# A change to a kernel

A Trainium2 kernel in raw Bass. Each change is traced through the code before it is run; then its result is given, and at the end why.

## The inputs

From the reference program:

~~~python
D_MODEL = 1024
BATCH = 1
SEQ = 1024
DEPTH = 2
DEC_BATCH = 8
DEC_SEQ = 1
PAST_LEN = 512
PAGE_SIZE = 128
N_A = DEPTH // 2
N_B = DEPTH - N_A
N_HEADS = 16
HEAD_DIM = D_MODEL // N_HEADS
CONV_W = 3
D_FF = -(-8 * D_MODEL // (3 * 256)) * 256
Q_BLOCK = 128
ALPHA = (2 * DEPTH) ** 0.25
BETA = (8 * DEPTH) ** -0.25
LN_EPS = 1e-5
ATTN_SCALE = HEAD_DIM ** -0.5
FORGET_BIAS = 3.0
kernel_name = "yoco_shortconv_fox_decoder_step"
_drawn_inputs = setup_inputs
def setup_inputs(seed: int = 0) -> dict:
    key = jax.random.key(seed)
    ks = jax.random.split(key, 20)
    n_pages = PAST_LEN // PAGE_SIZE
    n_used = DEC_BATCH * n_pages
    n_pool = (5 * n_used + 3) // 4
    def nrm(k, shape, s):
        return jax.random.normal(k, shape, jnp.float32) * s
    page_table = jax.random.permutation(ks[0], n_pool)[:n_used].reshape(DEC_BATCH, n_pages).astype(jnp.int32)
    d_inv = D_MODEL ** -0.5
    return {
        "x_prompt": nrm(ks[1], (BATCH, SEQ, D_MODEL), 1.0),
        "x_sample": nrm(ks[2], (DEC_BATCH, DEC_SEQ, D_MODEL), 1.0),
        "cache_k": nrm(ks[3], (n_pool, PAGE_SIZE, N_HEADS, HEAD_DIM), 1.0),
        "cache_v": nrm(ks[4], (n_pool, PAGE_SIZE, N_HEADS, HEAD_DIM), 1.0),
        "cache_logf": jax.nn.log_sigmoid(FORGET_BIAS + nrm(ks[5], (n_pool, PAGE_SIZE, N_HEADS), 1.0)),
        "state_conv": nrm(ks[6], (N_A, DEC_BATCH, CONV_W - 1, D_MODEL), 1.0),
        "page_table": page_table,
        "a_w_in": nrm(ks[7], (N_A, D_MODEL, 3 * D_MODEL), d_inv),
        "a_conv_w": nrm(ks[8], (N_A, CONV_W, D_MODEL), CONV_W ** -0.5),
        "a_w_out": nrm(ks[9], (N_A, D_MODEL, D_MODEL), BETA * d_inv),
        "b_w_q": nrm(ks[10], (N_B, D_MODEL, D_MODEL), d_inv),
        "b_w_o": nrm(ks[11], (N_B, D_MODEL, D_MODEL), BETA * d_inv),
        "kv_w": nrm(ks[12], (D_MODEL, 2 * D_MODEL), d_inv),
        "f_w": nrm(ks[13], (D_MODEL, N_HEADS), d_inv),
        "f_b": FORGET_BIAS + nrm(ks[14], (N_HEADS,), 0.1),
        "ffn_w_gu": nrm(ks[15], (DEPTH, D_MODEL, 2 * D_FF), d_inv),
        "ffn_w_down": nrm(ks[16], (DEPTH, D_FF, D_MODEL), BETA * D_FF ** -0.5),
        "ln_g": 1.0 + nrm(ks[17], (DEPTH, 2, D_MODEL), 0.02),
        "ln_b": nrm(ks[18], (DEPTH, 2, D_MODEL), 0.02),
    }
def setup_inputs(seed=0):
    import zlib
    import numpy as np
    out = dict(_drawn_inputs(seed))
    spreads = {}
    factors = {'cache_logf': 3.489}
    for name, (base, spread) in spreads.items():
        noise = np.random.default_rng([zlib.crc32(name.encode()), seed]).standard_normal(out[name].shape)
        drawn = base * np.exp(spread * noise) if base else spread * noise
        out[name] = __import__('jax').numpy.asarray(drawn.astype(out[name].dtype))
    for name, factor in factors.items():
        out[name] = (out[name] * factor).astype(out[name].dtype)
    return out
~~~

## The kernel

This version passes the check below. Parts that the changes do not touch are left out, as marked.

~~~python
from contextlib import ExitStack
import numpy as np
import concourse.bass as bass
from concourse import mybir
from concourse.alu_op_type import AluOpType as ALU
F32 = mybir.dt.float32
F32R = mybir.dt.float32r
BF16 = mybir.dt.bfloat16
I32 = mybir.dt.int32
ACT = mybir.ActivationFunctionType
AX = mybir.AxisListType.X
P = 128
D = 1024
KB = D // P
TP = 1024
NS = 8
T = TP + NS
NCH = 3
CH = T // NCH
TB = TP // P
H = 16
DH = 64
# ... lines 23 to 33 left out
WR = 3
WCOLS = KB * P
# ... lines 36 to 50 left out
CUT = 5
# ... lines 52 to 74 left out
HALF = T // 2
HC = HALF // 2
KH = KB // 2
WQ = KH * P
NP = 2 * LAST
MULTS = 7
# ... lines 81 to 92 stand in the diff
               "formed": (GATED + FORMED) * LAST, "gate": 4 * LAST, "tsum": 5 + NCH, "phigh": 4 + FG, "plow": 4 + FG, "whole": 1 + NCH}
ALONE = (0, KB - 1)
IN_BANKS = ((0, 1, 2), (2, 7, 3))
PART = (1, 2, 0)
IN_PAIRS = 3 * (KB // 2 - 1)
TURN_BANK = (3, 4, 5, 6, 7, 1, 2, 3, 4, 5, 6, 7, 3, 4, 5, 6, 7)
# ... lines 99 to 104 left out
IN_COUNTS = {"wsum": 4 * IN_PAIRS, "whigh": MULTS * IN_PAIRS, "wlow": MULTS * IN_PAIRS, "made": 2 * MULTS * IN_PAIRS,
             "saved": 6 * IN_PAIRS, "formed": 8 * IN_PAIRS, "gate": 2 * (IN_PAIRS // 3), "tsum": 4, "phigh": 8, "plow": 8,
             "whole": 2 * (IN_PAIRS // 3), "a": 32 * ((IN_PAIRS + 1) // 2), "b": 32 * (IN_PAIRS // 2),
# ... lines 108 to 114 left out
    def at(self, k, n):
        return self.sems[k], n + self.start[k]
# ... lines 117 to 126 left out
def sl(t, c):
    return t[:, c * CH:(c + 1) * CH]
# ... lines 129 to 134 left out
def build(nc, a):
    ctx = ExitStack()
    with ctx:
# ... lines 138 to 140 left out
        WIDE = KB * T * 4
        X_AT = base
        XH_AT = X_AT + WIDE
        XL_AT = XH_AT + WIDE
        ZH_AT = XL_AT + WIDE
        ZL_AT = ZH_AT + WIDE
# ... lines 147 to 149 left out
        ROW = T * 4
        class Area:
            def __init__(self, at):
                self.at = at
            def put(self, name, shape, dt):
                size = int(np.prod(shape[1:])) * (2 if dt == BF16 else 4)
                t = nc.alloc_sbuf_tensor_at(name, shape, dt, offset=self.at)
                self.at += (size + 31) // 32 * 32
                return t
# ... lines 159 to 161 left out
        zh = Area(ZH_AT).put("zh", [P, KB, T], F32R)
        zl = Area(ZL_AT).put("zl", [P, KB, T], F32R)
        wa = Area(W_AT)
        whi = wa.put("whi", [P, WR, WCOLS], F32R)
        wlo = wa.put("wlo", [P, WR, WCOLS], F32R)
# ... lines 167 to 227 left out
        for q, (area, last) in enumerate(((sua, lo_ring[1]), (sxa, sxa))):
# ... lines 229 to 247 left out
        zout = Area(X_AT + 6 * ROW).put("zout", [P, 2, T], F32)
        ca = Area(sxa.at - 2 * ROW)
        csb = ca.put("csb", [P, T], F32)
        ubuf = ca.put("ubuf", [P, HIST + T], F32)
        assert ca.at <= X_AT + 6 * ROW
        ca = Area(X_AT + 6 * ROW)
        zbuf = ca.put("zbuf", [P, T], F32)
        bz = ca.put("bz", [P, T], F32)
        quad = [[Area(ZL_AT + 2 * (2 * r + t) * ROW).put(f"quad{r}{t}", [P, KH, HALF], F32) for t in range(2)] for r in range(2)]
        itraw = [Area(ZH_AT + 2 * i * ROW).put(f"itraw{i}", [P, KH, HALF], F32) for i in range(4)]
        ith = [Area(ZL_AT + 2 * i * ROW).put(f"ith{i}", [P, KH, HALF], F32R) for i in range(4)]
        itl = [Area(ZH_AT + 2 * i * ROW).put(f"itl{i}", [P, KH, HALF], F32R) for i in range(4)]
        izraw = Area(ZL_AT).put("izraw", [P, 5, T], F32)
        th = [Area(ZH_AT + 2 * i * ROW).put(f"th{i}", [P, KH, HALF], F32R) for i in range(4)]
        tl = [Area(ZL_AT + 2 * i * ROW).put(f"tl{i}", [P, KH, HALF], F32R) for i in range(4)]
# ... lines 263 to 270 stand in the diff
        even_hi = [Area(Z_END).put("even_hi0", [P, WCOLS], F32R), Area(W_AT).put("even_hi1", [P, WCOLS], F32R)]
        even_lo = [Area(Z_END + (1 + d) * WCOLS * 4).put(f"even_lo{d}", [P, WCOLS], F32R) for d in range(2)]
        even_raw = [Area(Z_END + (1 + d) * WCOLS * 4).put(f"even_raw{d}", [P, WCOLS], F32) for d in range(2)]
        fhi = ua.put("fhi", [P, KB * H], F32R)
        flo = Area(ua.at).put("flo", [P, KB * H], F32R)
        fraw = ua.put("fraw", [P, KB * H], F32)
        assert ua.at <= W_AT
        ka = Area(ZH_AT)
# ... lines 279 to 282 left out
        ktok = [ka.put("ktok0", [P, TB, P], F32), Area(ZH_AT + 3 * ROW + 2 * TB * P * 4).put("ktok1", [P, TB, P], F32)]
# ... lines 284 to 287 left out
        ka.at = Z_END
# ... lines 289 to 335 left out
        ps = ctx.enter_context(nc.psum_tensor("ps", [P, 8, 512], F32))
# ... lines 337 to 363 left out
        w_loaded = [sem(f"w_loaded{i}") for i in range(WR)]
# ... lines 365 to 367 left out
        free = [sem(f"free{c}") for c in range(NCH)]
# ... lines 369 to 404 left out
        at = {k: sem(f"at_{k}") for k in
              ("khi", "klo", "sfull", "sdr", "exp", "rinv", "rfull", "rcopy", "tfull", "pthi", "ptlo", "ofull", "ohalf", "osum", "odone")}
        oe_st = [sem(f"oe_st{e}") for e in range(2)]
        oe_add = [sem(f"oe_add{e}") for e in range(2)]
        sm = {k: sem(f"sm_{k}") for k in
              ("lgd", "prod", "sc", "qk", "qk2", "col", "tsc", "tlg", "sst", "slf", "soft", "exp", "pn",
               "pt", "pst", "pe", "mul", "o", "ofull", "osum", "done")}
# ... lines 412 to 416 left out
        o_lo = sem("o_lo")
# ... lines 418 to 421 left out
        def _(sp):
# ... lines 423 to 456 left out
            for c in range(NCH):
                sp.wait_ge(free[c], NCH)
# ... lines 459 to 564 left out
            def load_kvq(it, m, keys):
                freed, dst = used(g0 + 3 * it + m), None
                if isinstance(it, int) and it == 0:
                    if m < 2:
                        sp.wait_ge(w_hi, n0 + m - WR + 1)
# ... lines 570 to 653 left out
            sp.wait_ge(sm["osum"], 1)
# ... lines 655 to 693 left out
            for m in range(KB - 1):
                if m >= OS:
                    sp.wait_ge(o_lo, m - OS + 1)
# ... lines 697 to 712 left out
        def _(pool):
# ... lines 714 to 735 left out
            def low_of(n, raw, hi, lo):
                pool.wait_ge(w_hi, n + 1)
                pool.tensor_tensor(lo, raw, f32(hi), ALU.subtract).then_inc(w_lo, 1)
            def low(n, off):
                low_of(n, wraw[:, off % WR, :], whi[:, off % WR, :], wlo[:, off % WR, :])
# ... lines 741 to 744 left out
            for u in range(IN_PAIRS):
                for k in range(MULTS):
# ... lines 747 to 749 left out
                    pool.tensor_tensor(pair_w[u % 2]["lo"][k], pair_w[u % 2]["raw"][k], f32(pair_hi[k][:, :]),
                                       ALU.subtract).then_inc(ip["wlow"], 1)
# ... lines 752 to 769 left out
            def ln_low(i, c, a, b):
                s = ln[i]
                for m in range(a + a % 2, b, 2):
                    j = c * KB + m
                    pool.wait_ge(*s.at("hi", j + 1))
                    pool.tensor_tensor(sl(xl[:, m, :], c), ln_t[:, j % 6, :] if i == 1 else sl(x32[:, m, :], c),
                                       f32(sl(xh[:, m, :], c)), ALU.subtract).then_inc(s["lo"], 1)
            def proj_low(stage, i):
                n, g0 = SLOTS[stage], UNITS[stage]
                def whole(m):
                    return ln[i].at("r", NCH * (m + 1)) if i == 0 else (free[NCH - 1], g0 + m + 1)
                def chunk(m, c):
                    u = m - CUT
                    return free[u], g0 + CUT + c + 1
# ... lines 784 to 791 stand in the diff
                for m in range(CUT, KB):
                    ln_sum(i, m, chunk(m, 1), 1)
                ln_sum(i, CUT, chunk(CUT, 2), 2)
                ln_low(i, 0, 0, 2)
                ln_squares_sum(i, 1)
                low(n + KB, n + KB)
                ln_low(i, 0, 2, 6)
                ln_low(i, 0, 6, 8)
                low(n + KB + 1, n + KB + 1)
                for m in range(CUT + 1, KB):
                    ln_sum(i, m, chunk(m, 2), 2)
                low(n + KB + 2, n + KB + 2)
                low_of(n + KB + 3, fourth[:, :], fourth_hi[:, :], fourth_lo[:, :])
# ... lines 805 to 807 left out
            def down_low(i, nxt=None):
# ... lines 809 to 813 left out
                if nxt is not None:
                    extra_low(nxt, 2)
                    low(nxt + 1, 0)
                for m in range(1, KB):
                    ln_sum(i, m, chunk(m, 1), 1)
                    if m == 2:
                        ln_squares_sum(i, 0)
                for m in range(1, KB):
# ... lines 822 to 828 stand in the diff
                    ln_low(i, 1, 0, 4)
                ln_squares_sum(i, 2)
            def ffn_low(l):
                n0 = SLOTS[f"ffn{l}"]
                p = prs[l]
                def pair(u, q):
                    for k in range(MULTS):
# ... lines 836 to 840 left out
                        pool.tensor_tensor(pair_w[q]["lo"][k], pair_w[q]["raw"][k], f32(pair_hi[k][:, :]),
                                           ALU.subtract).then_inc(p["wlow"], 1)
# ... lines 843 to 868 left out
            def store_q(it, j):
# ... lines 870 to 872 left out
                for c in range(NCH):
                    pool.wait_ge(free[c], split)
# ... lines 875 to 937 left out
            def k_split(b, e):
# ... lines 939 to 943 left out
                pool.tensor_tensor(kl[e][:, :], kd[e][:, :], f32(kh[e][:, :]), ALU.subtract).then_inc(at["klo"], 1)
            def sample_values(b, g):
# ... lines 946 to 954 left out
                if g == 0:
                    pool.wait_ge(sm["osum"], taken)
# ... lines 957 to 966 left out
            def first_split():
# ... lines 968 to 971 left out
                pool.tensor_tensor(klf[:, :], kdf[:, :], f32(khf[:, :]), ALU.subtract).then_inc(at["klo"], 1)
# ... lines 973 to 1000 left out
            def last_sum(st):
# ... lines 1002 to 1004 left out
                if st:
                    pool.wait_ge(at["osum"], st)
                pool.wait_ge(at["ohalf"], st + 1)
                pool.tensor_tensor(ost[e * DH:(e + 1) * DH, cols], oe[e][0:DH, cols], otmp[:, st % 2, :], ALU.add).then_inc(at["osum"], 1)
            sample_values(KB - 1, 0)
            sample_values(KB - 1, 1)
            for st in range(PAIR):
                last_sum(st)
                if st + 2 < PPB:
                    pool.wait_ge(at["osum"], st + 1)
                    sample_values(KB - 1, st + 2)
            pool.wait_ge(at["osum"], PAIR)
# ... lines 1017 to 1024 left out
        def _(act):
            def high_of(n, raw, hi, rel):
                act.wait_ge(w_loaded[n % WR], 16 * (n // WR + 1))
# ... lines 1028 to 1030 left out
            def high(n, off, rel, r=None):
# ... lines 1032 to 1036 left out
                act.activation(whi[:, s, :], wraw[:, s, :], ACT.Copy).then_inc(w_hi, 1)
# ... lines 1038 to 1040 left out
            for i in range(TB):
                for half in range(2):
                    h = 2 * i + half
                    rows = ps[:, TURN_BANK[h], :].rearrange("p (k t) -> p k t", k=4)
                    act.wait_ge(in_t, h + 1)
                    act.activation(xh[:, 4 * half:4 * half + 4, i * P:(i + 1) * P], rows, ACT.Copy).then_inc(in_hi, 1)
# ... lines 1047 to 1054 left out
            rows = ps[:, TURN_BANK[2 * TB], 0:KB * NS].rearrange("p (k t) -> p k t", k=KB)
            act.activation(xh[:, :, TP:T], rows, ACT.Copy).then_inc(in_hi, 1)
            for half in range(2):
                act.activation(quad[half][1][:, :, TP - HALF:HALF], rows[:, KH * half:KH * half + KH, :], ACT.Copy).then_inc(in_hi, 1)
            high(2, 2, None)
            def conv_copy(b, c):
                act.wait_ge(full[c], NCH * b + 1)
                act.activation(sl(csb, c), ps[:, IN_BANKS[b][c], 0:CH], ACT.Copy).then_inc(free[c], 1)
            def in_t_high(k, summed):
                act.wait_ge(*ip.at("tsum", summed))
# ... lines 1065 to 1085 left out
            def conv_keep(i):
                for n in range(2):
                    act.activation(csave[:, 2 * i + 1 + n, :], zout[:, n, TP - HIST:T], ACT.Copy).then_inc(ip["whole"], 1)
# ... lines 1089 to 1108 left out
            def z_again(n, a0, a1):
                act.wait_ge(*ip.at("made", 2 * MULTS * IN_PAIRS))
                act.wait_ge(*ip.at(f"z{n}", 16))
                act.activation(zh[:, a0:a1, :], izraw[:, a0:a1, :], ACT.Copy).then_inc(ip["phigh"], 1)
# ... lines 1113 to 1125 left out
            act.activation(zh[:, 5:7, :], zout[:, :, :], ACT.Copy).then_inc(ip["phigh"], 1)
# ... lines 1127 to 1135 left out
            for c in range(NCH):
                act.wait_ge(bz_done, 4 * (IN_PAIRS // 3) + c + 1)
                act.activation(sl(zh[:, ALONE[1], :], c), sl(bz, c), ACT.Copy).then_inc(z_hi, 1)
# ... lines 1139 to 1184 left out
            def ffn_act(l):
# ... lines 1186 to 1188 left out
                def first_gate(c):
                    act.wait_ge(full[0], g0 + c + 1)
                    act.activation(silu[:, c, :], ps[:, 0, 0:CH], ACT.Silu).then_inc(free[0], 1)
                def second_gate(c):
                    act.wait_ge(full[2], g0 + c + 1)
                    act.wait_ge(free[1], g0 + c + 1)
                    act.activation(silu[:, c, :], ps[:, 2, 0:CH], ACT.Silu).then_inc(free[2], 1)
                def t_high(k):
                    act.wait_ge(*p.at("tsum", T_DONE[k]))
# ... lines 1198 to 1224 left out
                    act.activation(part, part, ACT.Silu).then_inc(p["gate"], 1)
                def gate_pair(i, first=False):
                    u = 2 * i
                    if first:
# ... lines 1229 to 1234 stand in the diff
                    else:
                        pair_high(u, i, 0, M_N2K2)
                        pair_high(u, i, 0, M_S4)
                    save_u2(u, (GATED + FORMED) * i - FORMED + 9)
# ... lines 1239 to 1245 left out
                def up_pair(i, last=False):
# ... lines 1247 to 1294 left out
                act.wait_ge(w_lo, n0 + 4)
                for k in range(2):
                    pair_high(0, 0, 0, k)
                t_high(T_2)
                for k in range(2, 4):
# ... lines 1300 to 1305 stand in the diff
                gate_pair(0, True)
                up_pair(0)
                with act.Fori(1, LAST - 1) as i:
                    gate_pair(i)
                    up_pair(i)
# ... lines 1311 to 1343 left out
            def first_v(c):
                act.wait_ge(full[1], UNITS["f"] + c + 1)
                act.activation(sl(stage[0], c), ps[:, 1, 0:CH], ACT.Copy).then_inc(free[1], 1)
            def first_q(c):
                w = min(CH, TP - c * CH)
                act.wait_ge(full[2], UNITS["f"] + c + 1)
                if w < CH:
                    act.activation(scol[:, 2, 0, :], ps[:, 2, w:CH], ACT.Copy, scale=QSCALE).then_inc(kv["x"], 1)
                act.activation(hl[:, 0, c * CH:c * CH + w], ps[:, 2, 0:w], ACT.Copy, scale=-QSCALE).then_inc(kv["qh"], 1)
            high(n0 + 2, n0 + 2, ffn[0].at("down", LAST * KB * NCH))
            ln_squares(1, 2, 0, 3)
            ln_out(1, 1, 0, 3)
# ... lines 1356 to 1364 stand in the diff
            first_q(1)
            ln_out(1, 2, 5, 8)
            first_v(2)
            act.wait_ge(free[1], UNITS["f"] + NCH)
            act.activation(scol[:, 0, 0, :], stage[0][:, TP:T], ACT.Copy).then_inc(kv["v"], 1)
            first_q(2)
            def forget():
                act.wait_ge(free[0], UNITS["f"] + NCH)
# ... lines 1373 to 1377 left out
            def take(g, dst, col, m, scale, done):
                for c in range(NCH):
                    act.wait_ge(full[c], g + 1)
                    act.activation(sl(dst, c), ps[:, c, 0:CH], ACT.Copy, scale=scale).then_inc(free[c], 1)
                act.wait_ge(free[NCH - 1], g + 1)
                act.activation(scol[:, col, bass.ds(m, 1), :].rearrange("p a t -> p (a t)"), dst[:, TP:T], ACT.Copy).then_inc(done, 1)
# ... lines 1384 to 1482 left out
            def o_half(st):
                e, j = st // STEPS, st % STEPS
                if st >= 2:
                    act.wait_ge(at["osum"], st - 1)
# ... lines 1487 to 1520 left out
            def o_high(m, src):
                act.activation(zh[:, m, 0:TP], src, ACT.Copy).then_inc(o_hi, 1)
# ... lines 1523 to 1528 left out
            act.activation(zh[:, :, TP:T], osm[:, :, :], ACT.Copy).then_inc(o_hi, 1)
# ... lines 1530 to 1532 left out
            act.wait_ge(at["osum"], PAIR)
# ... lines 1534 to 1537 left out
            def out_rows(i):
                rows = P if i < TB else NS
# ... lines 1540 to 1542 left out
                act.activation(yrow[0:rows, i % YR, 512:D], ps[0:rows, OBANK[i % 2] + 1, :], ACT.Copy).then_inc(orow_a, 1)
# ... lines 1544 to 1568 left out
        def _(dve):
# ... lines 1570 to 1573 left out
            for i in range(TB):
                for half in range(2):
                    h = 2 * i + half
                    dve.wait_ge(in_hi, IN_AT[h + 1])
                    dve.tensor_tensor(xl[:, 4 * half:4 * half + 4, i * P:(i + 1) * P],
                                      ps[:, TURN_BANK[h], :].rearrange("p (k t) -> p k t", k=4),
                                      f32(xh[:, 4 * half:4 * half + 4, i * P:(i + 1) * P]), ALU.subtract).then_inc(in_lo, 1)
            dve.wait_ge(in_hi, IN_AT[2 * TB + 1])
            dve.tensor_tensor(xl[:, :, TP:T], ps[:, TURN_BANK[2 * TB], 0:KB * NS].rearrange("p (k t) -> p k t", k=KB),
                              f32(xh[:, :, TP:T]), ALU.subtract).then_inc(in_lo, 1)
# ... lines 1584 to 1587 left out
            def conv_product(b, c):
# ... lines 1589 to 1591 left out
                dve.wait_ge(free[c], NCH * b + 1)
                dve.tensor_tensor(ubuf[:, HIST + c * CH:HIST + (c + 1) * CH], sl(csb, c), ps[:, IN_BANKS[b][c], 0:CH],
                                  ALU.mult).then_inc(free[c], 1)
# ... lines 1595 to 1618 left out
                dve.tensor_tensor(itraw[k][:, :, :], a[:, :, :], b[:, :, :], op).then_inc(ip["tsum"], 1)
# ... lines 1620 to 1735 left out
            def ln_center(i, c, a=0, b=KB):
                s = ln[i]
                for m in range(a, b):
                    dve.wait_ge(*s.at("mean", c + 1))
                    xm = sl(x32[:, m, :], c)
                    dve.tensor_tensor(xm, xm, ps[:, s.mean[c], 0:CH], ALU.subtract).then_inc(s["cent"], 1)
            def ln_spread(i, c, between=None):
                s = ln[i]
                cols = slice(c * CH, (c + 1) * CH)
                total = sl(ln_qb[:, 0, :], c)
                dve.wait_ge(*s.at("q", c * KB + 8))
                dve.tensor_tensor(ln_qb[:, 0:2, cols], ln_qb[:, 0:2, cols], ln_qb[:, 2:4, cols], ALU.add).then_inc(s["dsum"], 1)
                dve.wait_ge(*s.at("dsum", 3 * c + 1))
                dve.tensor_tensor(total, total, sl(ln_qb[:, 1, :], c), ALU.add).then_inc(s["dsum"], 1)
                if between is not None:
                    between()
                dve.wait_ge(*s.at("dsum", 3 * c + 2))
                dve.wait_ge(*s.at("s2", 2 * c + 2))
                dve.tensor_tensor(total, total, sl(ln_qa[:, 0, :], c), ALU.add).then_inc(s["dsum"], 1)
# ... lines 1755 to 1791 left out
            def ln_odd(i, c, blocks):
                s = ln[i]
                for m in blocks:
                    j = c * KB + m
                    dve.wait_ge(*s.at("hi", j + 1))
                    dve.scalar_tensor_tensor(sl(xl[:, m, :], c), ln_t[:, j % 6, :], vec[:, m, R_B + i:R_B + i + 1],
                                             f32(sl(xh[:, m, :], c)), ALU.add, ALU.subtract).then_inc(s["lod"], 1)
# ... lines 1799 to 1807 left out
            def proj(stage, i, first):
                g0 = UNITS[stage]
                s = ln[i]
                for m in range(CUT):
                    for c in range(NCH):
                        dve.wait_ge(full[c], g0 + m + 1)
                        xm = sl(x32[:, m, :], c)
                        if first:
                            dve.scalar_tensor_tensor(xm, f32(sl(xh[:, m, :], c)), ALPHA, ps[:, c, 0:CH],
                                                     ALU.mult, ALU.add).then_inc(free[c], 1)
                        else:
                            dve.tensor_tensor(xm, xm, ps[:, c, 0:CH], ALU.add).then_inc(free[c], 1)
                    for c in range(NCH):
                        xm = sl(x32[:, m, :], c)
                        dve.wait_ge(free[c], g0 + m + 1)
# ... lines 1823 to 1831 left out
                def take(m, c):
                    u = m - CUT
                    xm = sl(x32[:, m, :], c)
                    dve.wait_ge(full[u], g0 + CUT + c + 1)
                    if first:
                        dve.wait_ge(in_u, 4 * (IN_PAIRS // 3) + 2 * u + 2)
                    dve.tensor_tensor(xm, xm, ps[:, u, 0:CH], ALU.add).then_inc(free[u], 1)
# ... lines 1839 to 1864 left out
            def ffn_dve(l, i):
# ... lines 1866 to 1878 left out
                def z_low(grp):
# ... lines 1880 to 1882 left out
                    dve.tensor_tensor(lo, zraw[k][:, :, :], f32(hi), ALU.subtract).then_inc(p["plow"], 1)
# ... lines 1884 to 1903 left out
                def last_down(grp):
                    def take(c, a, b):
                        for m in range(a, b):
                            j = c * KB + m
                            down_sum(grp, m, c, j)
                    def rows(a, b):
# ... lines 1910 to 1928 left out
                    rows(0, 3)
                    ln_center(i, 1, 0, 2)
                    take(2, 1, 2)
                    rows(3, 5)
                    odd(1)
                    ln_center(i, 1, 2, 4)
                    take(2, 2, 3)
                    odd(3)
                    rows(5, 7)
                    ln_center(i, 1, 4, 6)
                    take(2, 3, 4)
                    odd(5)
                    rows(7, 8)
                    ln_center(i, 1, 6, 8)
# ... lines 1943 to 1957 stand in the diff
                    dve.tensor_tensor(sl(zfirst[:, 0, :], c), silu[:, c, :], ps[:, 1, 0:CH], ALU.mult).then_inc(free[1], 1)
                def second_product(c):
                    dve.wait_ge(*p.at("whole", c + 1))
                    dve.wait_ge(free[2], g0 + c + 1)
                    dve.tensor_tensor(sl(zfirst[:, 1, :], c), silu[:, c, :], ps[:, UP_BANK, 0:CH], ALU.mult).then_inc(p["tsum"], 1)
                def t_sum(k, a, b, op):
                    dve.tensor_tensor(traw[k][:, :, :], a, b, op).then_inc(p["tsum"], 1)
                def t_low(k, n):
                    dve.wait_ge(*p.at("phigh", n))
                    dve.tensor_tensor(tl[k][:, :, :], traw[k][:, :, :], f32(th[k][:, :, :]), ALU.subtract).then_inc(p["plow"], 1)
# ... lines 1968 to 1970 left out
                def last_sum(u, q):
                    raw = pair_w[q]["raw"]
                    dve.wait_ge(*p.at("wsum", 4 * u + 3))
                    dve.tensor_tensor(raw[M_S4], raw[M_N1K2], raw[M_S2], ALU.subtract).then_inc(p["wsum"], 1)
                def first_sums(u, i, q):
# ... lines 1976 to 1980 left out
                    dve.tensor_tensor(raw[M_S3], n1k1, n2k1, ALU.subtract).then_inc(p["wsum"], 1)
                    dve.tensor_tensor(raw[M_S2], raw[M_S1], n1k1, ALU.subtract).then_inc(p["wsum"], 1)
# ... lines 1983 to 2028 left out
                dve.tensor_tensor(x32[:, 1:KB:2, old], f32(xh[:, 1:KB:2, old]), f32(xl[:, 1:KB:2, old]), ALU.add).then_inc(p["tsum"], 1)
# ... lines 2030 to 2033 left out
                dve.wait_ge(*p.at("tsum", REBUILT))
                dve.wait_ge(*ln[i - 1].at("y", NCH * KB // 2))
                dve.wait_ge(*p.at("plow", 1))
                x11, x12 = (x32[:, 0:KH, t * HALF:(t + 1) * HALF] for t in range(2))
                x21, x22 = (x32[:, KH:KB, t * HALF:(t + 1) * HALF] for t in range(2))
                t_sum(T_1, x12, x11, ALU.subtract)
                first_sums(0, 0, 0)
                dve.wait_ge(*p.at("tsum", T_DONE[T_1]))
                t_sum(T_2, x22, traw[T_1][:, :, :], ALU.subtract)
                dve.wait_ge(full[NCH - 1], g0 + 3)
                last_sum(0, 0)
# ... lines 2045 to 2053 stand in the diff
                    dve.tensor_tensor(tl[T_3][:, :, :], traw[T_3][:, :, :], f32(th[T_3][:, :, :]), ALU.subtract).then_inc(p["whole"], 1)
                    t_low(T_4, 4)
                    weight_sums(1, 0, 1)
                def pairs(i, first=False, last=False):
                    pair(i, 0, first_next if first else lambda: weight_sums(2 * i + 1, i, 1))
                    pair(i, 1, None if last else lambda: weight_sums(2 * i + 2, i + 1, 0))
# ... lines 2060 to 2068 left out
            def first_f(c):
                dve.wait_ge(full[0], UNITS["f"] + c + 1)
                dve.tensor_scalar(sl(fz, c), ps[0:H, 0, 0:CH], fb[:, 0:1], None, ALU.add).then_inc(free[0], 1)
            def first_q_low(c):
                w = min(CH, TP - c * CH)
                dve.wait_ge(kv["qh"], c + 1)
                dve.scalar_tensor_tensor(hl[:, 1, c * CH:c * CH + w], ps[:, 2, 0:w], -QSCALE, f32(hl[:, 0, c * CH:c * CH + w]),
                                         ALU.mult, ALU.subtract).then_inc(free[2], 1)
            ln_scale(1, 1, range(0, 3))
            first_f(0)
            ln_center(1, 2, 3, 6)
            ln_odd(1, 1, range(1, 2))
            ln_scale(1, 1, range(3, 5))
# ... lines 2082 to 2087 stand in the diff
                ln_scale(1, 1, range(7, 8))
# ... lines 2089 to 2095 stand in the diff
            first_q_low(1)
            first_f(2)
            first_q_low(2)
            g0 = UNITS["kvq"]
# ... lines 2100 to 2110 left out
            def q_low(it, j):
                g, x = g0 + 3 * it + 1 + j, 2 * it + j
                for c in range(NCH):
                    w = min(CH, TP - c * CH)
                    dve.wait_ge(kv["qh"], NCH * x + c + 1)
                    dve.scalar_tensor_tensor(hl[:, 1, c * CH:c * CH + w], ps[:, c, 0:w], -QSCALE, f32(hl[:, 0, c * CH:c * CH + w]),
                                             ALU.mult, ALU.subtract).then_inc(free[c], 1)
            def v_low(it):
                for half in range(2):
                    dve.wait_ge(kv["vh"], 2 * it + half + 1)
                    for e in range(2):
                        low = dve.tensor_tensor(vst[:, e, 4 * half:4 * half + 4, 1, :],
                                                ps[:, 3 + half, :].rearrange("p (i e d) -> p e i d", i=4, e=2)[:, e],
                                                f32(vst[:, e, 4 * half:4 * half + 4, 0, :]), ALU.subtract)
                    low.then_inc(kv["vl"], 1)
# ... lines 2126 to 2131 left out
            def forget_first():
# ... lines 2133 to 2135 left out
                dve.scalar_tensor_tensor(fe[:, :], fw1[:, :], -1.0, fe[:, :], ALU.add, ALU.subtract).then_inc(kv["f"], 1)
# ... lines 2137 to 2139 left out
            def forget_rest():
                dve.wait_ge(free[0], UNITS["f"] + NCH)
# ... lines 2142 to 2144 left out
                dve.tensor_tensor(fz[:, :], fz[:, :], fl[:, :], ALU.subtract).then_inc(kv["f"], 1)
# ... lines 2146 to 2194 left out
            for t in range(2):
                rows = slice(t * DH, (t + 1) * DH)
# ... lines 2197 to 2207 left out
            dve.tensor_tensor(sst[:, :], sst[:, :], scm[:, :], ALU.subtract).then_inc(sm["soft"], 1)
# ... lines 2209 to 2224 left out
            def pt_low(b, st, g):
                tg = groups(st) + g
                dve.wait_ge(at["pthi"], groups(PAIR) * b + tg + 1)
                dve.tensor_tensor(ptl[st % 2][:, 4 * P * g:4 * P * g + turned(st, g)],
                                  ps[:, 4 + tg % 2, 0:turned(st, g)],
                                  f32(pth[st % 2][:, 4 * P * g:4 * P * g + turned(st, g)]),
                                  ALU.subtract).then_inc(at["ptlo"], 1)
# ... lines 2232 to 2254 left out
            def sample_sum(b):
# ... lines 2256 to 2258 left out
                dve.tensor_copy(opast[:, bass.ds(b, 1), :].rearrange("p a k -> p (a k)"),
                                ps[:, 1, VSUM:VSUM + KB]).then_inc(sm["osum"], 1)
# ... lines 2261 to 2263 left out
            dve.tensor_tensor(onew[:, :, :].rearrange("p k b -> p (k b)"), ps[:, 7, SCOL:SCOL + KB * NS],
                              scol[:, 0, :, :].rearrange("p k b -> p (k b)"), ALU.mult).then_inc(sm["osum"], 1)
# ... lines 2266 to 2273 left out
            def o_low(m, src):
                dve.wait_ge(o_hi, o_count(m))
                dve.tensor_tensor(zl[:, m, 0:TP], src, f32(zh[:, m, 0:TP]), ALU.subtract).then_inc(o_lo, 1)
# ... lines 2277 to 2280 left out
            dve.wait_ge(sm["osum"], NS + 1)
# ... lines 2282 to 2284 left out
            dve.tensor_tensor(zl[:, 0:5, TP:T], osm[:, 0:5, :], f32(zh[:, 0:5, TP:T]), ALU.subtract).then_inc(o_lo, 1)
            for m in range(3, KB - 1):
                if m == 5:
                    dve.wait_ge(at["osum"], PAIR)
# ... lines 2289 to 2293 left out
            def out_rows(i):
                rows = P if i < TB else NS
# ... lines 2296 to 2298 left out
                dve.tensor_copy(yrow[0:rows, i % YR, 0:512], ps[0:rows, OBANK[i % 2], :]).then_inc(orow_d, 1)
# ... lines 2300 to 2310 left out
        def _(pe):
            def passes(out, w_h, w_l, m_h, m_l, start, stop, onto=False):
                pe.matmul(out, w_h, m_h, start=start, stop=False, skip_group_check=onto)
                pe.matmul(out, w_h, m_l, start=False, stop=False, skip_group_check=onto)
                return pe.matmul(out, w_l, m_h, start=False, stop=stop, skip_group_check=onto)
            def triple(n, g, mh, ml, after, ready=None, weights=None, order=(((0,), (1,), (2,)),) * NCH):
                if weights is None:
                    weights = [(whi[:, (n + u) % WR, :], wlo[:, (n + u) % WR, :], P) for u in range(NCH)]
                for c in range(NCH):
                    for us in order[c]:
                        for u in us:
# ... lines 2322 to 2324 left out
                            pe.wait_ge(free[u], g + c)
# ... lines 2326 to 2339 left out
            def ln_mean(i, c):
                s = ln[i]
                pe.wait_ge(*s.at("s1", s.pieces.total(KB - 1, c)))
                pe.matmul(ps[:, s.mean[c], 0:CH], mean_w[:, :], sl(ln_s1, c), start=True, stop=True).then_inc(s["mean"], 1)
            def ln_var(i, c):
                s = ln[i]
                pe.wait_ge(*s.at("dsum", 3 * c + 3))
                if c:
                    pe.wait_ge(*s.at("rstd", 6 * c - 5))
                for j in range(c * BPC, (c + 1) * BPC):
                    mm = pe.matmul(ps[0:TC, s.var[c], VCOL + j:VCOL + j + 1], ln_qb[:, 0, j * TC:(j + 1) * TC], var_w[:, :],
                                   start=True, stop=True)
                mm.then_inc(s["var"], 1)
            def ln_bc(i, c):
                s = ln[i]
                pe.wait_ge(*s.at("diag", c + 1))
# ... lines 2356 to 2362 stand in the diff
                        (0, 2, 3): [lambda: ln_bc(i, 1)], (1, 1, 1): [lambda: ln_var(i, 2)], (1, 2, 1): [lambda: ln_bc(i, 2)]}
            def unit(n, off, g, mh, ml, ready=None):
                s = off % WR
                pe.wait_ge(w_hi, n + 1)
                pe.wait_ge(w_lo, n + 1)
                for c in range(NCH):
                    if not (isinstance(g, int) and g == 0):
                        pe.wait_ge(free[c], g)
                    for k in range(KB):
                        if ready is not None:
                            ready(c, k)
                        mm = passes(ps[:, c, 0:CH], whi[:, s, k * P:(k + 1) * P], wlo[:, s, k * P:(k + 1) * P],
# ... lines 2375 to 2431 left out
            def in_pair(u):
# ... lines 2433 to 2449 left out
                for h in range(2):
                    if u:
                        pe.wait_ge(*ip.at("formed", 8 * u - 1 + h))
                    else:
                        pe.wait_ge(free[h], NCH)
# ... lines 2455 to 2473 left out
            pe.wait_ge(free[2], NCH)
            pe.wait_ge(*ip.at("saved", 6 * IN_PAIRS))
            for j in range(3):
                pe.wait_ge(w_hi, NCH + j + 1)
                pe.wait_ge(w_lo, NCH + j + 1)
                for c in range(NCH):
                    pe.wait_ge(free[c], NCH + j)
                    in_piece(c, IN_BANKS[1][c], whi[:, j, :], ilo[j])
            pe.wait_ge(*ip.at("formed", 8 * IN_PAIRS))
            pe.wait_ge(*ip.at("whole", 2 * (IN_PAIRS // 3)))
# ... lines 2484 to 2492 left out
            def ffn_pe(l):
# ... lines 2494 to 2512 left out
                def pair(i, q):
# ... lines 2514 to 2531 left out
                    for c in range(2):
                        pe.wait_ge(free[c], g0 + 3)
# ... lines 2534 to 2537 left out
                    pe.wait_ge(*p.at("whole", 1 + NCH))
# ... lines 2539 to 2594 left out
                def up_block(c):
# ... lines 2596 to 2598 left out
                    else:
                        pe.wait_ge(*p.at("tsum", UP_DONE[c - 1]))
# ... lines 2601 to 2603 left out
                    mm.then_inc(p["whole"], 1)
# ... lines 2605 to 2615 left out
                last_down()
            ffn_pe(0)
            n0, g0 = SLOTS["kvq"], UNITS["kvq"]
            def ready_f(c, k):
# ... lines 2620 to 2626 stand in the diff
                    for i in range(4):
                        mm = pe.transpose(ps[:, bank + half, i * P:(i + 1) * P],
                                          src[:, (4 * half + i) * P:(4 * half + i + 1) * P], ident[:, :])
                    mm.then_inc(done, 1)
# ... lines 2631 to 2680 left out
            for c in range(NCH):
                pe.wait_ge(free[c], UNITS["o"])
# ... lines 2683 to 2704 left out
            def scores(b, st, t):
# ... lines 2706 to 2715 left out
                if st == PAIR - 2 and t == 0:
                    pe.wait_ge(sm["osum"], b + 1)
# ... lines 2718 to 2739 left out
            def values(b, st, g):
# ... lines 2741 to 2747 left out
                for k in (2 * g, 2 * g + 1):
                    last = k == 2 * n - 1
# ... lines 2750 to 2764 left out
            def sample_sum(b):
                pe.wait_ge(sm["o"], PPB * b + PPB + 2)
                pe.wait_ge(sm["osum"], b + 1)
# ... lines 2768 to 2795 left out
            pe.wait_ge(sm["osum"], 1)
# ... lines 2797 to 2804 left out
            pe.wait_ge(at["sdr"], 2 * PAIR * KB)
            sample_sum(KB - 1)
            def first_o(g):
                n = SLOTS["o"]
# ... lines 2809 to 2824 stand in the diff
                unit(SLOTS["o"] + m, SLOTS["o"] + m, UNITS["o"] + m, zh, zl)
            triple(SLOTS["o"] + CUT, UNITS["o"] + CUT, zh, zl, ln_first_part(2))
            ffn_pe(1)
            def out_rows(i):
                rows = P if i < TB else NS
                for half in range(2):
                    c = (i * P + rows - 1) // CH
# ... lines 2832 to 2853 left out
def o_count(m):
    return m + 1 if m < 3 else m + 2
# ... lines 2856 to 2886 left out
~~~

## The check

Each version is built for the chip and then run in the instruction-level simulator with its race detector on. The run must end, and the outputs must be finite and agree with the reference within bounds. A version can fail by a data race, a semaphore race, a deadlock, NaN or inf, wrong values, a read of memory that it has not written, or a refusal by the build. The simulator fills memory that was never written with NaN and refuses most reads of bytes that still belong to an earlier tile.

## Change 1, to the kernel above

~~~diff
--- before.py
+++ after.py
@@ -81,12 +81,12 @@
 BANK_A, BANK_C, BANK_E = (3, 4), (5, 6), (0, 1)
 M_N1K1, M_N1K2, M_S2, M_S1, M_S3, M_N2K2, M_S4 = range(MULTS)
 T_2, T_1, T_4, T_3 = range(4)
-UP_DONE = (1, 3, 7)
+UP_DONE = (1, 3, 8)
 REBUILT = 2
-T_DONE = {T_1: 4, T_2: 5, T_4: 6, T_3: 8}
+T_DONE = {T_1: 4, T_2: 5, T_4: 6, T_3: 7}
 UP_BANK = 7
 FOUR_ORDER = (((0,), (1,), (2,)), ((0,), (1,), (2,)), ((1,), (2,), (0,)))
-FIRST_ORDER = (((0,), (1,), (2,)), ((0,), (1,), (2,)), ((0, 1), (2,)))
+FIRST_ORDER = (((0,), (1,), (2,)), ((0, 1), (2,)), ((0, 1), (2,)))
 GATED = 8
 FORMED = 12
 PAIR_COUNTS = {"wsum": 4 * NP, "whigh": MULTS * NP, "wlow": MULTS * NP, "made": 2 * MULTS * NP, "saved": 6 * NP,
@@ -263,8 +263,8 @@
         traw = [Area(ZL_AT + 2 * i * ROW).put(f"traw{i}", [P, KH, HALF], F32) for i in range(4)]
         fourth = Area(ZH_AT + 2 * T_2 * ROW).put("fourth", [P, WCOLS], F32)
         zfirst = Area(ZH_AT + 2 * T_4 * ROW).put("zfirst", [P, 2, T], F32)
-        fourth_hi = Area(ZL_AT + 2 * T_3 * ROW).put("fourth_hi", [P, WCOLS], F32R)
-        fourth_lo = Area(ZL_AT + (2 * T_3 + 1) * ROW).put("fourth_lo", [P, WCOLS], F32R)
+        fourth_hi = Area(ZH_AT + 2 * T_1 * ROW).put("fourth_hi", [P, WCOLS], F32R)
+        fourth_lo = Area(ZH_AT + (2 * T_3 + 1) * ROW).put("fourth_lo", [P, WCOLS], F32R)
         silu = Area(ZH_AT + 2 * T_3 * ROW).put("silu", [P, NCH, CH], F32)
         zraw = [Area(ZL_AT + 2 * i * ROW).put(f"zraw{i}", [P, 2, T], F32) for i in range(2)]
         zraw.append(Area(XL_AT + 6 * ROW).put("zraw2", [P, 2, T], F32))
@@ -784,8 +784,8 @@
                 for m in range(CUT - 1):
                     low(n + m + WR, n + m + WR)
                     ln_sum(i, m + 1, whole(m + 1))
+                low(n + CUT - 1 + WR, n + CUT - 1 + WR)
                 ln_sum(i, CUT, chunk(CUT, 0), 0)
-                low(n + CUT - 1 + WR, n + CUT - 1 + WR)
                 for m in range(CUT + 1, KB):
                     ln_sum(i, m, chunk(m, 0), 0)
                 ln_squares_sum(i, 0)
@@ -822,7 +822,7 @@
                     ln_sum(i, m, chunk(m, 2), 2)
                     if i == 1 and m in (2, 3, 4, 5):
                         ln_low(i, 0, 2 * (m - 2), 2 * (m - 1))
-                    if m == (2 if i == 1 else 5):
+                    if m == 2:
                         ln_squares_sum(i, 1)
                 if i == 1:
                     low(nxt + 2, nxt + 2)
@@ -1229,6 +1229,7 @@
                         act.wait_ge(*p.at("tsum", T_DONE[T_3]))
                     save_m1(u)
                     if first:
+                        act.wait_ge(*p.at("tsum", UP_DONE[NCH - 1]))
                         t_high(T_3)
                         act.wait_ge(*p.at("zout", 32))
                         t_high(T_4)
@@ -1300,6 +1301,7 @@
                     pair_high(0, 0, 0, k)
                 first_gate(2)
                 second_gate(2)
+                act.wait_ge(*p.at("whole", NCH))
                 t_high(T_1)
                 for k in range(4, MULTS):
                     pair_high(0, 0, 0, k)
@@ -1356,9 +1358,9 @@
             ln_squares(1, 2, 3, 6)
             first_v(0)
             ln_out(1, 1, 3, 5)
+            first_q(0)
             ln_squares(1, 2, 6, 8)
             ln_out(1, 1, 5, 8)
-            first_q(0)
             ln_root(1, 2)
             first_v(1)
             ln_out(1, 2, 0, 5)
@@ -1943,15 +1945,18 @@
                     take(2, 4, 5)
                     odd(7)
                     take(2, 5, 6)
-                    ln_spread(i, 1, lambda: take(2, 6, 8))
+                    if i == 1:
+                        ln_spread(i, 1, lambda: take(2, 6, 8))
+                    else:
+                        ln_spread(i, 1)
+                        take(2, 6, 8)
                     ln_eps(i, 1)
                     if i == 1:
                         ln_rstd(i, 1)
                         ln_center(i, 2, 0, 3)
                     else:
-                        ln_center(i, 2, 0, 2)
                         ln_rstd(i, 1)
-                        ln_center(i, 2, 2, 8)
+                        ln_center(i, 2)
                 def first_product(c):
                     dve.wait_ge(full[1], g0 + c + 1)
                     dve.wait_ge(free[0], g0 + c + 1)
@@ -2045,9 +2050,9 @@
                 dve.wait_ge(*p.at("tsum", T_DONE[T_2]))
                 t_sum(T_4, x21, traw[T_2][:, :, :], ALU.subtract)
                 first_product(2)
+                t_sum(T_3, x22, x12, ALU.subtract)
                 t_low(T_2, 1)
                 second_product(2)
-                t_sum(T_3, x22, x12, ALU.subtract)
                 t_low(T_1, 2)
                 def first_next():
                     dve.wait_ge(*p.at("phigh", 3))
@@ -2082,6 +2087,7 @@
             ln_center(1, 2, 6, 8)
             ln_scale(1, 1, range(5, 6))
             ln_odd(1, 1, range(3, 4))
+            first_q_low(0)
             def last_rows():
                 ln_scale(1, 1, range(6, 7))
                 ln_odd(1, 1, range(5, 6))
@@ -2089,7 +2095,6 @@
                 ln_odd(1, 1, range(7, 8))
             ln_spread(1, 2, last_rows)
             ln_eps(1, 2)
-            first_q_low(0)
             ln_rstd(1, 2)
             first_f(1)
             ln_rows(1, 2)
@@ -2356,7 +2361,7 @@
                 pe.matmul(ps[:, s.bc[c], 0:CH], one[0:TC, :], ln_g[:, c * BPC:(c + 1) * BPC, :].rearrange("p b t -> p (b t)"),
                           start=True, stop=True).then_inc(s["bc"], 1)
             def ln_first_part(i):
-                return {(1, 0, 3): [lambda: ln_mean(i, 0)], (1, 2, 3): [lambda: ln_var(i, 0)],
+                return {(1, 0, 3): [lambda: ln_mean(i, 0)], (1, 2, 6): [lambda: ln_var(i, 0)],
                         (2, 0, 3): [lambda: ln_mean(i, 1)], (2, 0): [lambda: ln_bc(i, 0)]}
             def ln_second_part(i):
                 return {(0, 1, 4): [lambda: ln_var(i, 1), lambda: ln_mean(i, 2)],
@@ -2620,7 +2625,7 @@
                 pe.wait_ge(*ln[1].at("lod" if k % 2 else "lo", (c * KB + k) // 2 + 1))
             triple(SLOTS["f"], UNITS["f"], xh, xl,
                    {(0, 0): [lambda: ln_var(1, 1)], (0, 1, 4): [lambda: ln_mean(1, 2)], (0, 1, 6): [lambda: ln_bc(1, 1)],
-                    (1, 1, 4): [lambda: ln_var(1, 2)], (1, 2, 3): [lambda: ln_bc(1, 2)]},
+                    (1, 1): [lambda: ln_var(1, 2)], (1, 2, 6): [lambda: ln_bc(1, 2)]},
                    ready_f, [(fhi, flo, H), (ehi[2], elo[2], P), (whi[:, 0, :], wlo[:, 0, :], P)], FIRST_ORDER)
             def transposes(src, bank, done):
                 for half in range(2):
@@ -2809,16 +2814,14 @@
                 s = n % WR
                 pe.wait_ge(w_hi, n + 1)
                 pe.wait_ge(w_lo, n + 1)
-                for last in range(2):
+                for c in range(NCH):
+                    pe.wait_ge(free[c], g)
+                for k in range(KB):
+                    pe.wait_ge(o_lo, o_count(k))
                     for c in range(NCH):
-                        if not last:
-                            pe.wait_ge(free[c], g)
-                        for k in range(KB - 1, KB) if last else range(KB - 1):
-                            if c == 0:
-                                pe.wait_ge(o_lo, o_count(k))
-                            mm = passes(ps[:, c, 0:CH], whi[:, s, k * P:(k + 1) * P], wlo[:, s, k * P:(k + 1) * P],
-                                        sl(zh[:, k, :], c), sl(zl[:, k, :], c), k == 0, k == KB - 1)
-                        if last:
+                        mm = passes(ps[:, c, 0:CH], whi[:, s, k * P:(k + 1) * P], wlo[:, s, k * P:(k + 1) * P],
+                                    sl(zh[:, k, :], c), sl(zl[:, k, :], c), k == 0, k == KB - 1)
+                        if k == KB - 1:
                             mm.then_inc(full[c], 1)
             first_o(UNITS["o"])
             for m in range(1, CUT):
~~~

### Trace

1. The hunks, in order.
- Constants: `UP_DONE` last entry 7→8, `T_DONE[T_3]` 8→7, and `FIRST_ORDER[1]` becomes ((0,1),(2,)).
- `fourth_hi` moves from ZL row 6 to ZH row 2. `fourth_lo` moves from ZL row 7 to ZH row 7.
- Pool `proj_low`: one `low` moves ahead of one `ln_sum`.
- Pool `down_low`: `ln_squares_sum(i, 1)` always runs at m == 2.
- ACT `gate_pair`: new wait on `tsum` UP_DONE[2] before `t_high(T_3)`.
- ACT: new wait `whole` ≥ 3 before `t_high(T_1)`.
- ACT: `first_q(0)` moves earlier.
- DVE `last_down`: spread, take and center are reordered for i != 1.
- DVE: the T_3 sum moves ahead of `t_low(T_2, 1)` and `second_product(2)`.
- DVE: `first_q_low(0)` moves ahead of `ln_spread(1, 2, ...)`.
- PE hooks: `ln_var(i,0)` to (1,2,6), `ln_var(1,2)` to (1,1), `ln_bc(1,2)` to (1,2,6).
- PE `first_o`: loops become k outer, c inner over banks 0..2, with waits on `o_lo` and `free`.

2. `tsum` counts. The passing constants give second_product(0)=1, rebuild=2, second_product(1)=3, T_1=4, T_2=5, T_4=6, second_product(2)=7, T_3=8. The new DVE order makes T_3=7 and second_product(2)=8, total 8 = `5 + NCH`. The constants match. The first `gate_pair` wait before `save_m1` now stops at 7. Does `save_m1` need second_product(2)? Its body is left out. Count 7 still covers the last T sum, which is the last of the sums reading `x32`.

3. The moved areas. ROW = 1032·4 = 4128 bytes and a fourth weight is 4096, so each fits one row. ZH now holds `fourth` in row 0, `fourth_hi` in row 2, `zfirst` in rows 4–5, `silu` in row 6 and `fourth_lo` in row 7: disjoint. `th[T_1]` covers rows 2–3. Could it overwrite `fourth_hi` while PE reads it? `act.wait_ge(*p.at("whole", NCH))` precedes it, and the third PE `whole` increment follows up_block(2). `th[T_3]` covers rows 6–7. It waits for `tsum` 8, whose producer waited `whole` ≥ 3 and read `silu`. Both overlaps close. `traw[T_3]` in ZL rows 6–7 no longer meets `fourth_hi/lo`, so T_3 may run before `whole` reaches 3.

4. Can the new `whole` ≥ 3 wait be met by another increment? DVE also increments `whole`, in `first_next`, but only after `second_product(2)` has waited for 3. Can it deadlock? The printed wait of up_block(2) is `tsum` ≥ UP_DONE[1] = 3, already passed. ACT has issued gates 2 beforehand. No cycle is visible.

5. `proj_low`. The moved `low` waits for `w_hi` n+8, and the ring slot it needs is freed by PE unit 4. The `ln_sum` it now precedes waits for chunk 0 of unit 5. The printed lines show no dependence of the former on the latter. `w_lo` order is unchanged.

6. `down_low` and `last_down` for i=3. `ln_spread(3,1)` waits `q` ≥ 16 and `s2` ≥ 4 before take(2,6,8). Pool reaches the chunk-1 squares sum after block 2 of chunk 2, and DVE has issued take(2,1..6) by then, so pool is not held by takes 6 and 7. `ln_rstd` before all of `ln_center(i, 2)` needs ACT's root ahead of ACT's chunk-2 squares. That ACT order is left out, and nothing printed contradicts it.

7. The first f/v/q triple. ACT runs first_v(0), ln_out(1,1,3,5), first_q(0). The last waits `full[2]` for chunk 0. PE's hooks in chunk 0 are ln_var(1,1), ln_mean(1,2) and ln_bc(1,1), all before u=2. `first_v(0)` has already waited for u=1, so first_q(0) needs nothing later from ACT. DVE `first_q_low(0)` waits `qh` ≥ 1, and ln_scale(3,5), which ln_out(3,5) needs, is issued earlier.

8. Chunk 1 with (0,1) paired. PE needs `lod` of block 7, produced in `last_rows` inside `ln_spread(1,2)`, which needs ACT squares and pool sums but not the chunk-1 matmuls. Then `ln_var(1,2)` after u=1 waits `dsum` 9, given by that same spread. `ln_eps` follows, then rstd and diag, then `ln_bc(1,2)` at k=6 of u=2. u=2 needs `free[2]` from first_q_low(0), now issued before the spread. How `triple` looks up key (1,1) within a pair is left out. For `ln_first_part`, (1,2,6) is a valid key in the default order and adds no wait.

9. `first_o`. With CH = 344, chunk 2 is columns 688..1031, and TP = 1024, so `sl(zh[:, k, :], 2)` and `sl(zl[:, k, :], 2)` include the eight sample columns 1024..1031. Who writes those? ACT: `act.activation(zh[:, :, TP:T], osm[:, :, :], ACT.Copy).then_inc(o_hi, 1)`. DVE: `dve.tensor_tensor(zl[:, 0:5, TP:T], osm[:, 0:5, :], f32(zh[:, 0:5, TP:T]), ...).then_inc(o_lo, 1)`. `o_high` and `o_low` write only `0:TP`.

10. Which count stands for those columns? `o_count(m)` is m+1 for m < 3, otherwise m+2. The numbers are 1, 2, 3 for blocks 0..2, then one skipped value (4), then 5, 6, 7, 8, 9 for blocks 3..7. The skipped increment is the sample one: DVE issues it just before `for m in range(3, KB - 1)`. So `o_lo` = 4 is the first value that says the sample columns of blocks 0..4 are ready.

11. The old loop by hand. At c=0 it waits k=0..6, reaching `o_lo` ≥ 8, and only later runs c=2. Every sample-column read of blocks 0..4 came after count 4.
The new loop: k=0 waits `o_lo` ≥ 1, then c=0, 1, 2 at once. At c=2, PE streams `zh[:, 0, 688:1032]` and `zl[:, 0, 688:1032]` with only count 1. k=1 does so with 2, k=2 with 3. From k=3 (count 5) the reads are covered.

12. Does some other wait order them? `w_hi` and `w_lo` concern weights, and `free[c]` ≥ g concerns banks. Immediately before, PE runs `sample_sum(KB - 1)`. DVE copies that result into `opast` and then passes `dve.wait_ge(sm["osum"], NS + 1)` before its sample subtract. So `osm` depends on PE's last sample sum, and no wait placed before it can prove the later `zh[:, :, TP:T]` write. In `first_o` nothing waits on `sm["osum"]`, `o_hi` or `o_lo` ≥ 4 before the first c=2 matmul. The Trainium skill's architecture page says engines run in parallel and order only through semaphores. The ACT/DVE writes and the PE reads of those bytes are therefore unordered.

13. Accumulation itself is fine: the three groups sit in banks 0, 1 and 2, each starting at k == 0 and stopping at k == 7, and `full[c]` is incremented at k == 7.

14. Weighing. The FFN re-layout closes on the `whole` and `tsum` waits, and the first triple shows no cycle. The fault that does not depend on left-out lines is in `first_o`: the sample columns of `zh`/`zl` blocks 0..2 are read in chunk 2 before the increment that covers them. Stale contents could also yield wrong values, but the race detector should meet the unordered SBUF accesses first. The forecast is a data race.

Verdict before the run: it fails with a data race (chance of passing: 5 in 100).

### Result

The version failed with a data race.

~~~text
PsumBankConflict: PSUM bank conflict (core 0): DVE READ(ps) and the earlier PE WRITE(ps) both use PSUM bank 1, partitions 0-31, and nothing orders them: the earlier instruction is PE instruction #11778 and engine DVE is only synchronized with PE instructions through #11772.
Prior Instruction I-17631 :  PE Matmult out=[dt.float32@ps_set+512:[[4096, 128], [1, 344]]] in=[dt.float32r@zh_52_set+344:[[8256, 128], [1, 344]], dt.float32r@wlo_55_set:[[3072, 128], [1, 128]]] start_tensor_calc=False stop_tensor_calc=False tile_size=(128, 128) tile_position=(0, 0) 
Current Instruction I-8404 : DVE TensorCopy wait:S[sm_ofull]>=8 out=[dt.float32@opast_73_set+56:[[64, 128], [1, 8]]] in=[dt.float32@ps_set+896:[[4096, 128], [1, 8]]]  update:S[sm_osum]++1
~~~

## Trying a fix

The prior PE matmul writes `ps+512`, bank 1, from `zh+344` and `wlo`: chunk 1, k = 0 of `first_o`. The current DVE copy reads `ps+896`, column 384 of bank 1, into `opast+56`, which is 8 * 7: the last `sample_sum`. The old loop finished k = 0 to 6 of bank 0, with `o_lo` at least 8, before bank 1; the new k-outer loop enters bank 1 at count 1. PE's `sm["osum"]` wait of b + 1 = 8 covers only `onew` and seven copies. The eighth makes `NS + 1`, awaited by DVE before the sample subtract that raises `o_lo` to 4. Count 4 therefore orders this copy and the sample columns of steps 9 to 12. Waiting before the first c = 1 matmul keeps the k-outer loop and bank 0's early start.

~~~diff
--- before.py
+++ after.py
@@ -2820,4 +2820,6 @@
                     pe.wait_ge(o_lo, o_count(k))
                     for c in range(NCH):
+                        if k == 0 and c == 1:
+                            pe.wait_ge(o_lo, o_count(3) - 1)
                         mm = passes(ps[:, c, 0:CH], whi[:, s, k * P:(k + 1) * P], wlo[:, s, k * P:(k + 1) * P],
                                     sl(zh[:, k, :], c), sl(zl[:, k, :], c), k == 0, k == KB - 1)
~~~

`o_count(3) - 1` is 4, the sample subtract's increment, which follows the eighth `opast` copy and the `zh` sample write. Banks 1 and 2 and the sample columns of blocks 0 to 4 are then ordered. No count total changes, and the subtract should not need the delayed matmuls. The sample columns of `zl` blocks 5 to 7 rest on left-out lines, and the second projection and FFN, with their moved normalisation steps, were not yet reached. Passing is likelier than not. Chance of passing: 77 in 100.

The patched version passed the check.

The run confirms that count 4 orders the bank 1 copy and that the second projection and FFN pass too; the patched version was not run on a chip. The patch cures the fault. Chunk 1's k = 0 now also waits for the sample subtract, which bank 1 does not need: `sm["osum"]` ≥ `NS + 1` would order the reported copy there, with `o_lo` ≥ 4 before c == 2; that form was not run. That `onew` comes before the copies rests on left-out lines.

## Why change 1 failed

The rule comes from the message: two engines may not use one PSUM bank in the same 32-partition quadrant unordered, even at disjoint columns. The matmul covers columns 0 to 343 and the copy 384 to 391, so only the bank is shared. `free[1]` does not count this reader. Before the change, the late `o_lo` waits of chunk 0 protected bank 1 by program order.

A second rule governs the sample columns: `o_lo` reaches 4 only after their writes for blocks 0 to 4, so a chunk 2 read of blocks 0 to 2 needs that count.

A chip would be harmed too if the accesses overlap: the Trainium skill's PSUM page reports `PSUM_COLLISION` and wrong reads even at disjoint columns of one bank. Not run on a chip.

The trace in hindsight. The forecast of a data race was right, but by another pair than the one reported: steps 9 to 12 named the SBUF sample columns of `zh`/`zl`. Step 12 even cites the DVE copy into `opast`, yet passes over banks with "`free[c]` ≥ g concerns banks"; that semaphore does not cover the copy's read of bank 1. Step 14 is false: "the race detector should meet the unordered SBUF accesses first"; it met PSUM bank 1 first. Step 13 checked only the accumulation in banks 0, 1 and 2. The sample-column fault follows from the printed lines, though no run printed it; the patched version closes it with the same wait for count 4. Steps 2, 5, 6 and 8 leaned partly on left-out lines; the patched version keeps those changes and passes, which settles them for the simulator.

To carry over. When a change makes PE touch a PSUM bank earlier, list every read and write of that bank by another engine in the same 32-partition quadrants, at any column, and find what orders each against the moved writes; the old, later waits may have been the only protection.
